# Retention output, attention output and the layer-A gate moved to token-major form, with a staged mix that transposes on TensorE; later turn-around for the conformer gate

A Trainium2 kernel in Tile, reviewed for correctness before it was run.

## The reference

~~~python
import jax, jax.numpy as jnp
from jax import lax
import numpy as np
D_MODEL = 2048
BATCH = 1
SEQ = 256
DEPTH = 2
N_RET_HEADS = 8
RET_HEAD_DIM = 128
RET_WIDTH = N_RET_HEADS * RET_HEAD_DIM
N_MLA_HEADS = 8
MLA_NOPE_DIM = 128
MLA_ROPE_DIM = 64
MLA_QK_DIM = MLA_NOPE_DIM + MLA_ROPE_DIM
MLA_V_DIM = 128
MLA_Q_RANK = 512
MLA_KV_RANK = 512
MLA_WIDTH = N_MLA_HEADS * MLA_V_DIM
MIX_WIDTH_A = RET_WIDTH + MLA_WIDTH
SPLIT_A = (RET_WIDTH, 2 * RET_WIDTH, 3 * RET_WIDTH,
           3 * RET_WIDTH + MLA_Q_RANK,
           3 * RET_WIDTH + MLA_Q_RANK + MLA_KV_RANK,
           3 * RET_WIDTH + MLA_Q_RANK + MLA_KV_RANK + MLA_ROPE_DIM)
IN_WIDTH_A = SPLIT_A[-1] + MIX_WIDTH_A
CONV_WIDTH = D_MODEL
CONV_KERNEL = 31
IN_WIDTH_C = 3 * CONV_WIDTH
CHUNK = 128
Q_BLOCK = 128
ROPE_BASE = 10000.0
EPS = 1e-6
N_EVEN = (DEPTH + 1) // 2
N_ODD = DEPTH // 2
kernel_name = 'hybrid_retention_mla_conformer'
def rms_norm(x, g):
    xf = x.astype(jnp.float32)
    y = xf * lax.rsqrt(jnp.mean(xf * xf, axis=-1, keepdims=True) + EPS)
    return (y * g.astype(jnp.float32)).astype(x.dtype)
def layer_norm(x, g, b):
    xf = x.astype(jnp.float32)
    mu = jnp.mean(xf, axis=-1, keepdims=True)
    xc = xf - mu
    y = xc * lax.rsqrt(jnp.mean(xc * xc, axis=-1, keepdims=True) + EPS)
    return (y * g.astype(jnp.float32) + b.astype(jnp.float32)).astype(x.dtype)
def rope(x, pos):
    d = x.shape[-1]
    inv = ROPE_BASE ** (-jnp.arange(0, d, 2, dtype=jnp.float32) / d)
    ang = pos.astype(jnp.float32)[..., None] * inv
    cos = jnp.cos(ang)[:, :, None, :]
    sin = jnp.sin(ang)[:, :, None, :]
    xf = x.astype(jnp.float32)
    x1, x2 = xf[..., : d // 2], xf[..., d // 2:]
    out = jnp.concatenate([x1 * cos - x2 * sin, x2 * cos + x1 * sin], axis=-1)
    return out.astype(x.dtype)
def retention_chunkwise(q, k, v):
    f32 = jnp.float32
    B, S, H, dk = q.shape
    dv = v.shape[-1]
    nc = S // CHUNK
    log_g = jnp.log1p(-(2.0 ** (-5.0 - jnp.arange(H, dtype=f32))))
    qc = q.astype(f32).reshape(B, nc, CHUNK, H, dk)
    kc = k.astype(f32).reshape(B, nc, CHUNK, H, dk) * (dk ** -0.5)
    vc = v.astype(f32).reshape(B, nc, CHUNK, H, dv)
    idx = jnp.arange(CHUNK, dtype=f32)
    rel = idx[:, None] - idx[None, :]
    causal = rel >= 0
    dmask = jnp.where(causal[None], jnp.exp(log_g[:, None, None] * jnp.where(causal, rel, 0.0)[None]), 0.0)
    scores = jnp.einsum('bnihd,bnjhd->bnhij', qc, kc) * dmask
    inner = jnp.einsum('bnhij,bnjhe->bnihe', scores, vc)
    to_end = jnp.exp(log_g[None, :] * (CHUNK - 1.0 - idx)[:, None])
    kv = jnp.einsum('bnjhd,jh,bnjhe->bnhde', kc, to_end, vc)
    chunk_decay = jnp.exp(log_g * CHUNK)[None, :, None, None]
    def step(state, kv_n):
        return chunk_decay * state + kv_n, state
    _, prev = lax.scan(step, jnp.zeros((B, H, dk, dv), f32), jnp.moveaxis(kv, 1, 0))
    prev = jnp.moveaxis(prev, 0, 1)
    from_start = jnp.exp(log_g[None, :] * (idx + 1.0)[:, None])
    cross = jnp.einsum('bnihd,ih,bnhde->bnihe', qc, from_start, prev)
    return (inner + cross).reshape(B, S, H, dv)
def causal_attention_blocked(q, k, v):
    f32 = jnp.float32
    B, S, H, d = q.shape
    dv = v.shape[-1]
    nb = S // Q_BLOCK
    scale = d ** -0.5
    kf = k.astype(f32)
    vf = v.astype(f32)
    qb = jnp.moveaxis(q.astype(f32).reshape(B, nb, Q_BLOCK, H, d), 1, 0)
    key_pos = jnp.arange(S)
    neg = jnp.finfo(f32).min
    def one_block(args):
        q_blk, bi = args
        s = jnp.einsum('bqhd,bkhd->bhqk', q_blk, kf) * scale
        q_pos = bi * Q_BLOCK + jnp.arange(Q_BLOCK)
        s = jnp.where((key_pos[None, :] <= q_pos[:, None])[None, None], s, neg)
        p = jax.nn.softmax(s, axis=-1)
        return jnp.einsum('bhqk,bkhe->bqhe', p, vf)
    out = lax.map(one_block, (qb, jnp.arange(nb)))
    return jnp.moveaxis(out, 0, 1).reshape(B, S, H, dv)
def layer_retention_mla(x, pos, norm_g, w_in, q_a_norm_g, w_q_b, kv_a_norm_g, w_kv_b,
                        q_norm_g, k_norm_g, ret_norm_g, w_out):
    B, S, _ = x.shape
    h = rms_norm(x, norm_g)
    proj = h @ w_in
    rq, rk, rv, cq, ckv, krope, gate = jnp.split(proj, list(SPLIT_A), axis=-1)
    rq = rope(rq.reshape(B, S, N_RET_HEADS, RET_HEAD_DIM), pos)
    rk = rope(rk.reshape(B, S, N_RET_HEADS, RET_HEAD_DIM), pos)
    rv = rv.reshape(B, S, N_RET_HEADS, RET_HEAD_DIM)
    ret = retention_chunkwise(rq, rk, rv)
    ret = rms_norm(ret, ret_norm_g.reshape(N_RET_HEADS, RET_HEAD_DIM)).reshape(B, S, RET_WIDTH)
    q = (rms_norm(cq, q_a_norm_g) @ w_q_b).reshape(B, S, N_MLA_HEADS, MLA_QK_DIM)
    kv = (rms_norm(ckv, kv_a_norm_g) @ w_kv_b).reshape(B, S, N_MLA_HEADS, MLA_NOPE_DIM + MLA_V_DIM)
    k_nope, v = kv[..., :MLA_NOPE_DIM], kv[..., MLA_NOPE_DIM:]
    k_rope = jnp.broadcast_to(krope[:, :, None, :], (B, S, N_MLA_HEADS, MLA_ROPE_DIM))
    k = jnp.concatenate([k_nope, k_rope], axis=-1)
    q = rms_norm(q, q_norm_g)
    k = rms_norm(k, k_norm_g)
    q = jnp.concatenate([q[..., :MLA_NOPE_DIM], rope(q[..., MLA_NOPE_DIM:], pos)], axis=-1)
    k = jnp.concatenate([k[..., :MLA_NOPE_DIM], rope(k[..., MLA_NOPE_DIM:], pos)], axis=-1)
    att = causal_attention_blocked(q, k, v).reshape(B, S, MLA_WIDTH)
    mix = jnp.concatenate([ret, att], axis=-1).astype(x.dtype) * jax.nn.silu(gate)
    return x + mix @ w_out
def layer_conformer_conv(x, norm_g, w_in, conv_w, conv_b, ln_g, ln_b, w_out):
    h = rms_norm(x, norm_g)
    a, b, gate = jnp.split(h @ w_in, 3, axis=-1)
    u = a * jax.nn.sigmoid(b)
    u = lax.conv_general_dilated(
        u, conv_w[:, None, :].astype(u.dtype), window_strides=(1,),
        padding=[(CONV_KERNEL - 1, 0)], dimension_numbers=('NWC', 'WIO', 'NWC'),
        feature_group_count=CONV_WIDTH) + conv_b
    u = jax.nn.silu(layer_norm(u, ln_g, ln_b))
    return x + (u * jax.nn.silu(gate)) @ w_out
def setup_inputs(seed: int = 0) -> dict:
    key = jax.random.key(seed)
    ks = jax.random.split(key, 24)
    f32 = jnp.float32
    def nrm(k, shape, scale):
        return jax.random.normal(k, shape, f32) * scale
    def gain(k, shape):
        return 1.0 + 0.02 * jax.random.normal(k, shape, f32)
    x = jax.random.normal(ks[0], (BATCH, SEQ, D_MODEL), f32)
    offs = jax.random.randint(ks[1], (BATCH, 1), 0, 1024, dtype=jnp.int32)
    positions = offs + jnp.arange(SEQ, dtype=jnp.int32)[None, :]
    E, O = N_EVEN, N_ODD
    return {
        'x': x,
        'positions': positions,
        'a_norm_g': gain(ks[2], (E, D_MODEL)),
        'a_w_in': nrm(ks[3], (E, D_MODEL, IN_WIDTH_A), D_MODEL ** -0.5),
        'a_q_a_norm_g': gain(ks[4], (E, MLA_Q_RANK)),
        'a_w_q_b': nrm(ks[5], (E, MLA_Q_RANK, N_MLA_HEADS * MLA_QK_DIM), MLA_Q_RANK ** -0.5),
        'a_kv_a_norm_g': gain(ks[6], (E, MLA_KV_RANK)),
        'a_w_kv_b': nrm(ks[7], (E, MLA_KV_RANK, N_MLA_HEADS * (MLA_NOPE_DIM + MLA_V_DIM)), MLA_KV_RANK ** -0.5),
        'a_q_norm_g': gain(ks[8], (E, MLA_QK_DIM)),
        'a_k_norm_g': gain(ks[9], (E, MLA_QK_DIM)),
        'a_ret_norm_g': gain(ks[10], (E, RET_WIDTH)),
        'a_w_out': nrm(ks[11], (E, MIX_WIDTH_A, D_MODEL), MIX_WIDTH_A ** -0.5),
        'c_norm_g': gain(ks[12], (O, D_MODEL)),
        'c_w_in': nrm(ks[13], (O, D_MODEL, IN_WIDTH_C), D_MODEL ** -0.5),
        'c_conv_w': nrm(ks[14], (O, CONV_KERNEL, CONV_WIDTH), CONV_KERNEL ** -0.5),
        'c_conv_b': 0.02 * jax.random.normal(ks[15], (O, CONV_WIDTH), f32),
        'c_ln_g': gain(ks[16], (O, CONV_WIDTH)),
        'c_ln_b': 0.02 * jax.random.normal(ks[17], (O, CONV_WIDTH), f32),
        'c_w_out': nrm(ks[18], (O, CONV_WIDTH, D_MODEL), CONV_WIDTH ** -0.5),
    }
def reference(x, positions, a_norm_g, a_w_in, a_q_a_norm_g, a_w_q_b, a_kv_a_norm_g, a_w_kv_b,
              a_q_norm_g, a_k_norm_g, a_ret_norm_g, a_w_out,
              c_norm_g, c_w_in, c_conv_w, c_conv_b, c_ln_g, c_ln_b, c_w_out):
    for layer in range(DEPTH):
        i = layer // 2
        if layer % 2 == 0:
            x = layer_retention_mla(x, positions, a_norm_g[i], a_w_in[i], a_q_a_norm_g[i], a_w_q_b[i],
                                    a_kv_a_norm_g[i], a_w_kv_b[i], a_q_norm_g[i], a_k_norm_g[i],
                                    a_ret_norm_g[i], a_w_out[i])
        else:
            x = layer_conformer_conv(x, c_norm_g[i], c_w_in[i], c_conv_w[i], c_conv_b[i],
                                     c_ln_g[i], c_ln_b[i], c_w_out[i])
    return x
_drawn_inputs = setup_inputs
def setup_inputs(seed=0):
    import zlib
    import numpy as np
    out = dict(_drawn_inputs(seed))
    spreads = {}
    factors = {'a_norm_g': 3.225,
     'a_q_a_norm_g': 8.0,
     'a_kv_a_norm_g': 8.0,
     'a_q_norm_g': 8.0,
     'a_k_norm_g': 8.0,
     'a_ret_norm_g': 20.629,
     'c_norm_g': 6.096,
     'c_conv_b': 11.728,
     'c_ln_g': 26.868,
     'c_ln_b': 26.642}
    for name, (base, spread) in spreads.items():
        noise = np.random.default_rng([zlib.crc32(name.encode()), seed]).standard_normal(out[name].shape)
        drawn = base * np.exp(spread * noise) if base else spread * noise
        out[name] = __import__('jax').numpy.asarray(drawn.astype(out[name].dtype))
    for name, factor in factors.items():
        out[name] = (out[name] * factor).astype(out[name].dtype)
    return out
~~~

## The kernel before

This version passed the check below.

Parts that the change does not touch are left out, as marked.

~~~python
from contextlib import ExitStack
import concourse.bass as bass
import concourse.bacc as bacc
import concourse.tile as tile
from concourse import mybir
F32 = mybir.dt.float32
F32R = mybir.dt.float32r
I32 = mybir.dt.int32
AF = mybir.ActivationFunctionType
ALU = mybir.AluOpType
AX = mybir.AxisListType
PSUM = bass.MemoryType.PSUM
P = 128
T = 256
D = 2048
KT = D // P
EPS = 1e-6
HEADS = 8
NOPE = 128
ROPE = 64
QK = NOPE + ROPE
SCALE = QK ** -0.5
TAPS = 31
RVC = 272
TAP_US = 0.396
TICK_US = 2.72
X1_US = 5.0
LN_LAG = 4.5
WARM = 9
ENG = {mybir.EngineType.PE, mybir.EngineType.Activation, mybir.EngineType.DVE}
MAGIC = 12582912.0
TWO_PI = 6.283185307179586
# ... lines 33 to 35 left out
HALF_PI = 1.5707963267948966
PI_LO = 3.1415925
CA = dict(g=0, invp=16, sgn=17, inv=18)
CA_N = 18 + 32
CB = dict(qa=0, kva=4, ret=8, qn=16, kn=17, cg=18, cb=34, lg=50, lb=66, qr=82, kr=146, cw=210)
CB_1 = 210
CB_N = CB_1 + KT * TAPS
def body(ctx, tc, a):
    nc = tc.nc
    act = nc.scalar.activation
    V = nc.vector
    G = nc.gpsimd
    wpool = ctx.enter_context(tc.tile_pool(name="wpool", bufs=1))
    spool = ctx.enter_context(tc.tile_pool(name="spool", bufs=1))
    cpool = ctx.enter_context(tc.tile_pool(name="cpool", bufs=1))
    tpool = ctx.enter_context(tc.tile_pool(name="tpool", bufs=6))
    mpool = ctx.enter_context(tc.tile_pool(name="mpool", bufs=2))
    psm = ctx.enter_context(tc.tile_pool(name="psm", bufs=4, space=PSUM))
    psx = ctx.enter_context(tc.tile_pool(name="psx", bufs=4, space=PSUM))
# ... lines 55 to 58 left out
    def slot(i, dt=F32):
        return spool.tile([P, 2048], dt, tag=f"s{i}", name=nm(f"s{i}"))
    def tmp(dt=F32):
        return tpool.tile([P, 512], dt, tag="t", name=nm("t"))
    def small(n=16):
        return mpool.tile([P, n], F32, tag=f"m{n}", name=nm("m"), bufs=8)
    def mmps():
        return psm.tile([P, 512], F32, tag="mm", name=nm("mm"))
    def auxps():
        return psx.tile([P, 512], F32, tag="aux", name=nm("aux"))
    def ts(out, in0, s1, s2, op0, op1, eng=None):
        (eng or V).tensor_scalar(out=out, in0=in0, scalar1=s1, scalar2=s2, op0=op0, op1=op1)
    def tt(out, in0, in1, op, eng=None):
        (eng or V).tensor_tensor(out=out, in0=in0, in1=in1, op=op)
    def stt(out, in0, s, in1, op0, op1):
        V.scalar_tensor_tensor(out=out, in0=in0, scalar=s, in1=in1, op0=op0, op1=op1)
    def two(ap):
        return ap.rearrange("p (a t) -> p a t", a=2)
    def both(ap, n=2):
        return ap.unsqueeze(1).broadcast_to((ap.shape[0], n, ap.shape[1]))
    clock = [0]
# ... lines 80 to 83 left out
    lanes = [[], []]
    def tick(mid=False):
        clock[0] += 0.5
        if conv_on[0] and not mid:
# ... lines 88 to 95 left out
    def seq(start, steps, per=1):
        for i, f in enumerate(steps):
            later(start + i // per, f)
    def flush():
        while any(e[2] is not None for e in due) or any(lanes):
            clock[0] = int(clock[0]) + 0.5
            tick()
    class Stream:
# ... lines 104 to 113 left out
        def dma_to(self, u):
            while self.dma_n < min(u + 1, len(self.units)):
# ... lines 116 to 118 left out
                r = wpool.tile([P, n], F32, tag="raw", name=nm("raw"), bufs=3)
                self.first = lambda: nc.sync.dma_start(r[:, 0:n // 2], ap[:, 0:n // 2])
                for f in self.before.get(i, ()):
                    f()
                h = n // 2 if i == 0 else 0
                nc.sync.dma_start(r[:, h:n], ap[:, h:n])
                self.raw[i] = r
# ... lines 126 to 130 left out
        def hi_to(self, j):
            while self.hi_n < min(j + 1, 2 * len(self.units)):
# ... lines 133 to 135 left out
                hi = wpool.tile([P, n], F32R, tag="whi", name=nm("whi"), bufs=5)
                act(hi[:, :], self.raw[u][:, h * n:(h + 1) * n], AF.Copy)
                self.hi[self.hi_n] = hi
                self.hi_n += 1
        def lo_to(self, j):
            while self.lo_n < min(j + 1, 2 * len(self.units)):
                u, h, n = self.part(self.lo_n)
                lo = wpool.tile([P, n], F32R, tag="wlo", name=nm("wlo"), bufs=4)
                tt(lo[:, :], self.raw[u][:, h * n:(h + 1) * n], self.hi[self.lo_n][:, :].bitcast(F32),
                   ALU.subtract, self.units[u][1])
                self.lo[self.lo_n] = lo
                self.lo_n += 1
        def half(self, u, h):
            j = 2 * u + h
            self.lo_to(j + 3)
            self.hi_to(j + 4)
            clock[0] = int(clock[0]) + 0.5
            tick()
            return self.hi[j], self.lo[j]
    st = Stream()
    def mm3(ps, l, r, start, stop):
        (lh, ll), (rh, rl) = l, r
        mm = nc.tensor.matmul
        mm(ps, lh, rh, start=start, stop=False, skip_group_check=True)
        mm(ps, lh, rl, start=False, stop=False, skip_group_check=True)
        mm(ps, ll, rh, start=False, stop=stop, skip_group_check=True)
    def rs_chain(out, src, dim):
        n = out.shape[1]
        pn = out.shape[0]
        def t():
            return tmp()[:pn, :n] if n > 16 else small()[:pn, :n]
        v = t()
        ts(v, src, 1.0 / dim, EPS, ALU.mult, ALU.add)
        y = t()
        act(y, v, AF.Ln)
        act(y, y, AF.Exp, scale=-0.5)
        q = t()
        stt(q, y, -0.5, y, ALU.mult, ALU.mult)
        tt(q, q, v, ALU.mult)
        stt(out, q, 1.5, y, ALU.add, ALU.mult)
    u_cq = [st.add(a["w_first"][u], V) for u in range(8)]
    u_ckv = [st.add(a["w_in"][i], V) for i in range(4)]
    u_rv = [[st.add(a["w_rv"][2 * c + h], V) for h in range(2)] for c in range(4)]
    u_qk, u_b = {}, {}
    for h in range(HEADS):
        u_qk[h] = [st.add(a["w_in"][4 + 2 * h + i], V) for i in range(2)]
        if h < 7:
            u_b[h] = st.add(a["w_qb"][h] if h < 3 else a["w_kvb"][(2, 3, 0, 1)[h - 3]], V)
    u_gate = [st.add(a["w_in"][20 + i], V) for i in range(16)]
    u_out = [st.add(a["w_out"][i], V) for i in range(16)]
    u_ab = [st.add(a["c_in"][i], V if i < 4 else G) for i in range(32)]
    u_cg = [st.add(a["c_in"][32 + i], G if i < 14 else V) for i in range(16)]
    u_co1 = [st.add(a["c_out1"][i], V) for i in range(8)]
    u_co2 = [st.add(a["c_out2"][i], V) for i in range(8)]
    ca = cpool.tile([P, CA_N], F32, name="ca")
    cb = cpool.tile([P, CB_N], F32, name="cb")
    ident = cpool.tile([P, P], F32, name="ident")
    amask = cpool.tile([P, T], F32, name="amask")
    ones = cpool.tile([P, P], F32, name="ones")
    posi = slot(11, I32)
    G.memset(ones[:, :], 1.0)
    ones_r = cpool.tile([P, P], F32R, name="ones_r")
    nc.scalar.dma_start(ca[:, :], a["ca"])
    nc.scalar.preload_act_table_set("silu_and_others")
    act(ones_r[:, :], ones[:, :], AF.Copy)
    warm = auxps()
    for _ in range(WARM):
        nc.tensor.matmul(warm[:, 0:P], ones[:, :], ones[:, :], start=True, stop=True)
    xr = [slot(0), slot(1)]
    xh = [slot(2, F32R), slot(3, F32R)]
    xl = [slot(4, F32R), slot(5, F32R)]
    def kk(tiles, k):
        return tiles[k // 8][:, (k % 8) * T:(k % 8 + 1) * T]
    dmask = slot(10)
    def x_load(q):
        nc.sync.dma_start(xr[q // 4][:, (q % 4) * 512:(q % 4 + 1) * 512], a["x"][:, q * 512:(q + 1) * 512])
    def consts(what):
        if what == 0:
            nc.sync.dma_start(posi[:, 0:T + 2], a["pos"])
            nc.sync.dma_start(cb[:, 0:CB_1], a["cb"][:, 0:CB_1])
        elif what == 1:
            nc.sync.dma_start(dmask[:, :], a["dmask"])
        elif what == 2:
            nc.sync.dma_start(ident[:, :], a["ident"])
            nc.sync.dma_start(amask[:, :], a["amask"])
        else:
            nc.sync.dma_start(cb[:, CB_1:CB_N], a["cb"][:, CB_1:CB_N])
    def x_first():
        for k in range(2):
            nc.sync.dma_start(xr[0][:, k * T:(k + 1) * T], a["x"][:, k * T:(k + 1) * T])
            if k == 0:
                st.first()
    st.before[u_cq[0]] = [x_first]
    for q in range(1, 8):
        st.before[u_cq[q]] = [lambda q=q: x_load(q)]
    st.before[u_ckv[0]] = [lambda: consts(0)]
    st.before[u_rv[2][0]] = [lambda: consts(1)]
    st.before[u_rv[3][0]] = [lambda: consts(2)]
    st.before[u_rv[3][1]] = [lambda: consts(3)]
    def x_split(q):
        st.dma_to(q)
        for k in range(2 * q, 2 * q + 2):
            g = ca[:, k:k + 1]
            act(kk(xh, k), kk(xr, k), AF.Copy, scale=g)
            stt(kk(xl, k), kk(xr, k), g, kk(xh, k).bitcast(F32), ALU.mult, ALU.subtract)
            if k < 2:
                st.hi_to(k)
                st.lo_to(k)
    R = cpool.tile([P, T], F32, tag="R", name="R")
    e0 = cpool.tile([P, 1280], F32, tag="e", name="e0")
    Rt = cpool.tile([P, 2], F32, name="Rt")
# ... lines 247 to 270 left out
    def kgroup(units, ncols, nk, rhs, hook=None, bank=mmps):
# ... lines 272 to 294 left out
        return banks
    def pair(us, rhs):
        ps = mmps()
        for k in range(KT):
# ... lines 299 to 306 left out
    def half_of(tiles, t):
        return [v[:, t * P:(t + 1) * P] for v in tiles]
    def chunk(us, lhs, done=None):
        ps = [mmps(), mmps()]
        for k in range(KT):
# ... lines 312 to 325 left out
        return ps
    def xrhs(k):
        return kk(xh, k), kk(xl, k)
    ch = slot(7, F32R)
    cl = slot(8, F32R)
    rc = cpool.tile([P, 4], F32, name="rc")
# ... lines 332 to 346 left out
    def latent(banks, which):
        base = 1024 * which
        c = craw[0]
        sums = []
        def scale():
            for b in range(2):
                tt(two(c[:, base + 512 * b:base + 512 * b + 512]), two(banks[b][:, :]), both(R[:, :]), ALU.mult)
# ... lines 354 to 371 left out
    NA = T + 64
# ... lines 373 to 411 left out
    def norm_x():
        lnexp()
        bcast_rs(R[:, :], sq[:, 0:T], D)
        token_cols(Rt[:, :], sq[:, 0:T], D)
        craw.append(slot(6))
        latent(cq, 0)
# ... lines 418 to 420 left out
    later(19, rope_tables)
    ckv = [pair(u_ckv[0:2], xrhs), pair(u_ckv[2:4], xrhs)]
    latent(ckv, 1)
    vret = slot(9)
    for c in range(4):
        pst = [mmps(), mmps()]
        for uh in range(2):
            for h in range(2):
                hi, lo = st.half(u_rv[c][uh], h)
                for i in range(4):
                    k = uh * 8 + h * 4 + i
                    w = slice(i * RVC, (i + 1) * RVC)
                    rh, rl = xrhs(k)
                    for t in range(2):
                        tk = slice(t * P, (t + 1) * P)
                        mm3(pst[t][:, :RVC], (rh[:, tk], rl[:, tk]), (hi[:, w], lo[:, w]), k == 0, k == KT - 1)
        for t in range(2):
            n = RVC if c < 3 else 208
            act(vret[:, t * 1024 + c * RVC:t * 1024 + c * RVC + n], pst[t][:, 0:n], AF.Copy, scale=Rt[:, t:t + 1])
            if c == 3:
                act(krope[:, t, :], pst[t][:, 208:272], AF.Copy, scale=Rt[:, t:t + 1])
    ksq = cpool.tile([P, 2], F32, name="ksq")
    for t in range(2):
        m = tmp()
        act(m[:, 128:192], krope[:, t, :], AF.Square, accum_out=ksq[:, t:t + 1])
        tt(m[:, 0:64], krope[:, t, :], rt[:, 1, t, 0, :], ALU.mult)
        tt(m[:, 64:96], krope[:, t, 32:64], rt[:, 1, t, 1, 0:32], ALU.mult)
        tt(m[:, 96:128], krope[:, t, 0:32], rt[:, 1, t, 1, 32:64], ALU.mult)
        tt(kbase[:, t, :], m[:, 0:64], m[:, 64:128], ALU.add)
    retn = slot(13)
    ring = slot(1)
    def ret_rope(h, ps):
        m1 = ring[:, (h % 2) * 512:(h % 2) * 512 + 512]
        m2 = tmp()
        tt(two(m1), two(ps[:, :]), both(cosR), ALU.mult)
        tt(two(m2[64:128, :]), two(ps[0:64, :]), both(sinR[0:64, :]), ALU.mult)
        tt(two(m2[0:64, :]), two(ps[64:128, :]), both(sinR[64:128, :]), ALU.mult)
        tt(m1, m1, m2[:, :], ALU.add)
        return m1
    def ret_scores(h, m1):
        sps = auxps()
        nc.tensor.matmul(sps[:, 0:T], m1[:, T:T + P], m1[:, 0:T], start=True, stop=True)
        nc.tensor.matmul(sps[:, T:T + P], m1[:, T + P:2 * T], m1[:, P:T], start=True, stop=True)
        s = ring[:, 1024 + (h % 2) * 512:1024 + (h % 2) * 512 + 384]
        tt(s[:, 0:T], sps[:, 0:T], dmask[:, h * T:(h + 1) * T], ALU.mult)
        tt(s[:, T:T + P], sps[:, T:T + P], dmask[:, h * T:h * T + P], ALU.mult)
        later(3, lambda: ret_out(h, s))
    rbank = [None]
    def ret_out(h, s):
        if h % 2 == 0:
            rbank[0] = auxps()
        rps = rbank[0]
        o = (h % 2) * T
        nc.tensor.matmul(rps[:, o:o + T], vret[:, h * P:(h + 1) * P], s[:, 0:T], start=True, stop=False)
        nc.tensor.matmul(rps[:, o + P:o + T], vret[:, 1024 + h * P:1024 + (h + 1) * P], s[:, T:T + P], start=False, stop=True)
        if h % 2 == 1:
            sqr, hi, lo = tmp(), tmp(F32R), tmp(F32R)
            act(sqr[:, :], rps[:, :], AF.Square)
            act(hi[:, :], sqr[:, :], AF.Copy)
            tt(lo[:, :], sqr[:, :], hi[:, :].bitcast(F32), ALU.subtract)
            later(1.5, lambda: ret_norm(h - 1, rps, hi, lo))
    def ret_norm(h0, rps, hi, lo):
        rr = tmp()
        ps = auxps()
        nc.tensor.matmul(ps[:, :], ones_r[:, :], hi[:, :], start=True, stop=False)
        nc.tensor.matmul(ps[:, :], ones_r[:, :], lo[:, :], start=False, stop=True)
        rs_chain(rr[:, :], ps[:, :], P)
        for i in range(2):
            h = h0 + i
            stt(retn[:, h * T:(h + 1) * T], rps[:, i * T:(i + 1) * T], cb[:, CB["ret"] + h:CB["ret"] + h + 1],
                rr[:, i * T:(i + 1) * T], ALU.mult, ALU.mult)
    vm = slot(11)
    qkr = slot(12)
    qT = slot(14)
    kT = []
    rT = slot(6)
    gt = []
    def krz(h):
        t = rT if h < 4 else gt[-1]
        return t[:, 1024 + (h % 4) * T:1024 + (h % 4 + 1) * T]
    def bproj(u, base):
        pst = [mmps(), mmps()]
        for h in range(2):
            hi, lo = st.half(u, h)
            for i in range(2):
                k = 2 * h + i
                w = slice(i * 512, (i + 1) * 512)
                for t in range(2):
                    sl = slice(base + k * T + t * P, base + k * T + (t + 1) * P)
                    mm3(pst[t][:, :], (ch[:, sl], cl[:, sl]), (hi[:, w], lo[:, w]), k == 0, k == 3)
        return pst
    def evac_tok(dst, off, pst, which):
        for t in range(2):
            o = t * 1024 + off if which != 2 else t * 512
            r = rc[:, 2 * (which == 1) + t:2 * (which == 1) + t + 1]
            act(dst[:, o:o + 512], pst[t][:, :], AF.Copy, scale=r)
    def head_norm(which, t, nope):
        n0 = nope[:, t * 1024:(t + 1) * 1024]
        out = qkr[:, 1024 * which + t * 512:1024 * which + (t + 1) * 512]
        o3 = out.rearrange("p (h d) -> p h d", h=8)
        ssum = small()
        r = small()
        def per_head(ap, n):
            return ap.unsqueeze(2).broadcast_to((P, 8, n))
        def sums():
            for b in range(2):
                m = tmp()
                act(m[:, :], n0[:, b * 512:(b + 1) * 512], AF.Square)
                V.tensor_reduce(out=ssum[:, 4 * b:4 * b + 4], in_=m[:, :].rearrange("p (h d) -> p h d", h=4), axis=AX.X, op=ALU.add)
            if which == 0:
                m = tmp()
                act(m[:, :], out, AF.Square)
                V.tensor_reduce(out=ssum[:, 8:16], in_=m[:, :].rearrange("p (h d) -> p h d", h=8), axis=AX.X, op=ALU.add)
        def chain():
            if which == 0:
                tt(ssum[:, 0:8], ssum[:, 0:8], ssum[:, 8:16], ALU.add)
            else:
                V.tensor_scalar(out=ssum[:, 0:8], in0=ssum[:, 0:8], scalar1=ksq[:, t:t + 1], scalar2=None, op0=ALU.add)
            rs_chain(r[:, 0:8], ssum[:, 0:8], QK)
        def scale():
            n3 = n0.rearrange("p (h d) -> p h d", h=8)
            tt(n3, n3, per_head(r[:, 0:8], NOPE), ALU.mult)
            if which == 0:
                tt(o3, o3, per_head(r[:, 0:8], ROPE), ALU.mult)
            else:
                tt(o3, both(kbase[:, t, :], 8), per_head(r[:, 0:8], ROPE), ALU.mult)
        def rotate():
            m1 = tmp()
            m2 = tmp()
            a3 = m1[:, :].rearrange("p (h d) -> p h d", h=8)
            b3 = m2[:, :].rearrange("p (h d) -> p h d", h=8)
# ... lines 552 to 555 left out
        return [sums, chain, scale] + ([rotate] if which == 0 else [])
    def transpose_nope(which, dst, nope, hp):
        ps = auxps()
        for i in range(2):
# ... lines 560 to 585 left out
    for h in range(HEADS):
        m1 = ret_rope(h, pair(u_qk[h], xrhs))
        later(4, lambda h=h, m1=m1: ret_scores(h, m1))
        if h < 3:
            pst = bproj(u_b[h], 0)
            if h < 2:
                evac_tok(nope, h * 512, pst, 0)
            else:
                evac_tok(qkr, 0, pst, 2)
                heads_to_features(0, qT, nope)
        elif h < 7:
            pst = bproj(u_b[h], 1024)
            if h < 5:
                evac_tok(vm, (h - 3) * 512, pst, 1)
            else:
                if h == 5:
                    nope = slot(0)
                evac_tok(nope, (h - 5) * 512, pst, 1)
                if h == 6:
                    kT.append(slot(7))
                    gt.append(slot(8))
                    for i in range(HEADS):
                        b = 1 - i % 2
                        G.memset(krz(i)[64 * b:64 * b + 64, :], 0.0)
                    heads_to_features(1, kT[0], nope)
    att = []
    asl = []
    def att_scores(h):
        sps = auxps()
        ro = (h // 2) * T
        qn = qT[:, h * T:(h + 1) * T]
        kn = kT[0][:, h * T:(h + 1) * T]
        qr = rT[:, ro:ro + T]
        kr = krz(h)
        mm = nc.tensor.matmul
        mm(sps[:, 0:P], qn[:, 0:P], kn[:, 0:P], start=True, stop=False)
        mm(sps[:, 0:P], qr[:, 0:P], kr[:, 0:P], start=False, stop=True)
        mm(sps[:, P:384], qn[:, P:T], kn, start=True, stop=False)
        mm(sps[:, P:384], qr[:, P:T], kr, start=False, stop=True)
        s = asl[0][:, (h % 3) * 384:(h % 3 + 1) * 384]
        mx = small()
        cols = [(0, P), (P, 384)]
        for t in range(2):
            c0, c1 = cols[t]
            V.tensor_tensor_reduce(out=s[:, c0:c1], in0=sps[:, c0:c1], in1=amask[:, T - (c1 - c0):T], scale=1.0, scalar=-3.0e38,
                                   op0=ALU.add, op1=ALU.max, accum_out=mx[:, t:t + 1])
        V.tensor_scalar(out=mx[:, 2:4], in0=mx[:, 0:2], scalar1=-SCALE, scalar2=None, op0=ALU.mult)
        for t in range(2):
            c0, c1 = cols[t]
            act(s[:, c0:c1], s[:, c0:c1], AF.Exp, bias=mx[:, 2 + t:3 + t], scale=SCALE, accum_out=mx[:, 4 + t:5 + t])
        later(1, lambda: att_scale(h, s, mx, cols))
    def att_scale(h, s, mx, cols):
        V.reciprocal(mx[:, 6:8], mx[:, 4:6])
        for t in range(2):
            c0, c1 = cols[t]
            V.tensor_scalar(out=s[:, c0:c1], in0=s[:, c0:c1], scalar1=mx[:, 6 + t:7 + t], scalar2=None, op0=ALU.mult)
        later(2, lambda: att_transpose(h, s))
    def att_transpose(h, s):
        pt = auxps()
        for i in range(3):
            nc.tensor.transpose(pt[:, i * P:(i + 1) * P], s[:, i * P:(i + 1) * P], ident[:, :])
        pT = asl[0][:, 1152 + (h % 2) * 384:1152 + (h % 2 + 1) * 384]
        act(pT, pt[:, 0:384], AF.Copy)
        later(2, lambda: att_out(h, pT))
    def att_out(h, pT):
        ops = auxps()
        nc.tensor.matmul(ops[:, 0:T], vm[:, h * P:(h + 1) * P], pT[:, 0:T], start=True, stop=False)
        nc.tensor.matmul(ops[:, P:T], vm[:, 1024 + h * P:1024 + (h + 1) * P], pT[:, T:384], start=False, stop=True)
        if h == 0:
            att.append(slot(1))
        act(att[0][:, h * T:(h + 1) * T], ops[:, 0:T], AF.Copy)
    ATT0 = 9
    LAST = ATT0 + 2 * HEADS - 1
    def att_start():
        asl.append(slot(10))
        for h in range(HEADS):
            later(2 * h, lambda h=h: att_scores(h))
        later(2 * HEADS - 1, mix_start)
        later(2 * HEADS + 4, att_end)
    gt.insert(0, slot(0))
    mh, ml, x1 = [], [], []
    state = dict(gates=0, limit=0, mixed=0)
    def mix_start():
        mh.append(slot(9, F32R))
        ml.append(slot(12, F32R))
        nc.scalar.preload_act_table_set("silu_and_others")
        state["limit"] = 4
        mix_next()
    def att_end():
        mh.append(slot(10, F32R))
        ml.append(slot(7, F32R))
        x1.extend([slot(14), slot(11)])
        for i in range(2):
            G.dma_start(x1[i][:, :], a["xt"][:, i * 2048:(i + 1) * 2048])
        state["limit"] = 8
    def mix_next():
        j = state["mixed"]
        if j < min(state["limit"], state["gates"]):
            state["mixed"] += 1
            mix(2 * j, 2)
        if state["mixed"] < 7:
            later(1, mix_next)
    def mix(k, n):
        src = retn if k < 8 else att[0]
        sl = slice((k % 8) * T, (k % 8 + n) * T)
        m = tmp()[:, 0:n * T]
        g = gt[k // 8][:, sl]
        act(g, g, AF.Silu)
        tt(m, src[:, sl], g, ALU.mult)
        act(mh[k // 8][:, sl], m, AF.Copy)
        tt(ml[k // 8][:, sl], m, mh[k // 8][:, sl].bitcast(F32), ALU.subtract)
    later(ATT0, att_start)
    for j in range(8):
        o = (j % 4) * 512
        ps = pair(u_gate[2 * j:2 * j + 2], xrhs)
        if j == 7:
            while state["mixed"] < 7:
                clock[0] = int(clock[0]) + 0.5
                tick()
        tt(two(gt[j // 4][:, o:o + 512]), two(ps[:, :]), both(R[:, :]), ALU.mult)
        if j < 7:
            state["gates"] = j + 1
        else:
            mix(14, 2)
    flush()
    def mrhs(k):
        return kk(mh, k), kk(ml, k)
    yh = [slot(2, F32R), slot(3, F32R)]
    yl = [slot(4, F32R), slot(5, F32R)]
    e1 = cpool.tile([P, 1280], F32, tag="e", name="e1")
    R1 = cpool.tile([P, T], F32, tag="R", name="R1")[:, 0:2]
    def cg(k):
        return cb[:, CB["cg"] + k:CB["cg"] + k + 1]
    ssq = small()
    def x1_square(c):
        if c == 3:
            lnexp()
        for t in range(2):
            m = tmp()
            act(m[:, :], x1[t][:, c * 512:(c + 1) * 512], AF.Square, accum_out=ssq[:, 4 * t + c:4 * t + c + 1])
    def x1_turn(c):
        for b in range(2):
            ps = auxps()
            f = 4 * c + 2 * b
            for i in range(2):
                for t in range(2):
                    nc.tensor.transpose(ps[:, i * T + t * P:i * T + (t + 1) * P], x1[t][:, (f + i) * P:(f + i + 1) * P], ident[:, :])
            later(0.5, lambda f=f, ps=ps: y_hi(f, ps))
            later(1, lambda f=f, ps=ps: y_lo(f, ps))
    def y_hi(f, ps):
        for i in range(2):
            act(kk(yh, f + i), ps[:, i * T:(i + 1) * T], AF.Copy, scale=cg(f + i))
    def y_lo(f, ps):
        for i in range(2):
            stt(kk(yl, f + i), ps[:, i * T:(i + 1) * T], cg(f + i), kk(yh, f + i).bitcast(F32), ALU.mult, ALU.subtract)
    for c in range(4):
        ps = chunk(u_out[4 * c:4 * c + 4], mrhs)
        for t in range(2):
            xs = x1[t][:, c * 512:(c + 1) * 512]
# ... lines 745 to 747 left out
    def norm_x1():
        s = small()
        V.tensor_reduce(out=s[:, 0:2], in_=ssq[:, 0:8].rearrange("p (t c) -> p t c", t=2), axis=AX.X, op=ALU.add)
        rs_chain(R1[:, :], s[:, 0:2], D)
        nc.scalar.preload_act_table_set("sigmoid_and_others")
    def yrhs(k):
        return kk(yh, k), kk(yl, k)
    UP = TAPS - 1 + T
    upt = [slot(13), slot(9), slot(10)]
    def upad(c, lo, n):
        o = (c % 7) * UP + lo
        return upt[c // 7][:, o:o + n]
    for c in range(16):
# ... lines 761 to 766 left out
    def conv_ops(c):
        w = CB["cw"] + c * TAPS
        d = accs[c][:, 0:T]
        def first(acc, i):
            act(acc, upad(c, i, T), AF.Identity, bias=cb[:, CB["cb"] + c:CB["cb"] + c + 1], scale=cb[:, w + i:w + i + 1])
        def tap(i, acc):
            return lambda: stt(acc, upad(c, i, T), cb[:, w + i:w + i + 1], acc, ALU.mult, ALU.add)
# ... lines 774 to 785 left out
    K = e1[:, 1024:1280]
# ... lines 787 to 790 left out
    def ds(c):
        return kk(dd, c)
    def centre(c, src):
        tt(ds(c), src, K, ALU.subtract)
        spend(0.36)
# ... lines 796 to 914 left out
    def conv_fin(c):
        ps = accs[c]
        if c < 2:
            later(0.5, lambda: act(ds(c), ps[:, 0:T], AF.Copy))
            if c == 1:
                later(1.5, shift)
                freed.update((0, 1))
        else:
            centre_when(c, ps)
    def centre_when(c, ps):
        if shifted[0]:
            centre(c, ps[:, 0:T])
            freed.add(c)
        else:
            later(1, lambda: centre_when(c, ps))
    def glu(j, ps):
        sg = [tmp(), tmp()]
        for t in range(2):
            act(sg[t][:, 0:T], ps[t][:, T:512], AF.Sigmoid, scale=R1[:, t:t + 1])
        def product():
            for t in range(2):
                stt(sg[t][:, T:512], ps[t][:, 0:T], R1[:, t:t + 1], sg[t][:, 0:T], ALU.mult, ALU.mult)
            spend(0.84)
        def turned():
            for i in range(2):
                for t in range(2):
                    nc.tensor.transpose(ps[0][:, i * T + t * P:i * T + (t + 1) * P], sg[t][:, T + i * P:T + (i + 1) * P], ident[:, :])
        def place():
            for i in range(2):
                act(upad(2 * j + i, TAPS - 1, T), ps[0][:, i * T:(i + 1) * T], AF.Copy)
        lag = 1.5 if j == 0 else 3
        later(0.5, product)
        later(lag, turned)
        later(lag + 0.5, place)
        for i in range(2):
            later(lag + 1, lambda c=2 * j + i: conv_add(c))
    def conv_add(c):
        if c > 3 and c - 4 not in freed:
            later(0.5, lambda: conv_add(c))
            return
        accs[c] = auxps()
        lanes[c % 2].extend(conv_ops(c))
    later(1, norm_x1)
    conv_on[0] = pace
    for j in range(8):
        glu(j, chunk(u_ab[4 * j:4 * j + 4], yrhs))
    cgt = [slot(6), slot(1)]
    def gate(c, ps):
        g = [tmp(), tmp()]
        for t in range(2):
            act(g[t][:, :], ps[t][:, :], AF.Silu, scale=R1[:, t:t + 1])
        def turned():
            for i in range(4):
                for t in range(2):
                    nc.tensor.transpose(ps[i // 2][:, (i % 2) * T + t * P:(i % 2) * T + (t + 1) * P], g[t][:, i * P:(i + 1) * P], ident[:, :])
        def place():
            for b in range(2):
                o = (c % 2) * 1024 + b * 512
                act(cgt[c // 2][:, o:o + 512], ps[b][:, :], AF.Copy)
            gates[0] = 2 * c + 2
        later(1, turned)
        later(1.5, place)
    for c in range(4):
        ps = chunk(u_cg[4 * c:4 * c + 4], yrhs)
        def gate_when(c=c, ps=ps):
            if held and not ln_done[0]:
                held[0].append(lambda: gate(c, ps))
            else:
                gate(c, ps)
        later(0.5, gate_when)
    while not ln_done[0]:
        clock[0] = int(clock[0]) + 0.5
        tick()
    conv_on[0] = None
    def zrhs(k):
        z_need(k)
        return kk(zh, k), kk(zl, k)
    def store(c, t, ps, n):
        for i in range(n):
            w = 512 // n
            o = c * 512 + i * w
            xs = x1[t][:, o:o + w]
            tt(xs, ps[:, i * w:(i + 1) * w], xs, ALU.add)
            nc.sync.dma_start(a["out"][:, t * D + o:t * D + o + w], xs)
    banks = [auxps() for _ in range(4)]
    for k in range(KT):
        hi, lo = st.half(u_co1[k // 2], k % 2)
        l = zrhs(k)
        for t in range(2):
            for c in range(2):
                w = slice(c * 512, (c + 1) * 512)
                mm3(banks[2 * c + t][:, :], half_of(l, t), (hi[:, w], lo[:, w]), k == 0, k == KT - 1)
            if t == 0:
                tick(True)
    for i in range(4):
        store(i // 2, i % 2, banks[i][:, :], 1)
    for c in range(2):
        us = u_co2[4 * c:4 * c + 4]
        if c == 0:
            ps = chunk(us, zrhs)
            for t in range(2):
                store(2, t, ps[t], 1)
        else:
            chunk(us, zrhs, lambda t, ps: store(3, t, ps, 1 + t))
def layout(i):
    import numpy as np
    f = np.float32
    A = lambda n: np.asarray(i[n])
    o = {}
    def feat(v):
        return v.reshape(-1, P).T
    def duo(w):
        k, n = w.shape
        return np.ascontiguousarray(w.reshape(2, k // P // 2, P, n // 256, 256).transpose(3, 0, 2, 1, 4)).reshape(n // P, P, -1)
    def kmaj(w, nk):
        k, n = w.shape
        return np.ascontiguousarray(w.reshape(k // P // nk, nk, P, n).transpose(0, 2, 1, 3)).reshape(k // P // nk, P, nk * n)
    def chunks(w, c):
        k, n = w.shape
        return np.ascontiguousarray(w.reshape(k // P, P, n // c, c).transpose(2, 1, 0, 3))
    def wide(w):
        k, n = w.shape
        return np.ascontiguousarray(w.reshape(4, 4, P, n // 512, 512).transpose(3, 0, 2, 1, 4)).reshape(n // 128, P, 2048)
    x = A("x")[0]
    o["xt"] = x.reshape(2, P, D).transpose(1, 0, 2).reshape(P, -1)
    o["x"] = np.ascontiguousarray(x.T.reshape(KT, P, T).transpose(1, 0, 2)).reshape(P, -1)
    pos = A("positions")[0]
    o["pos"] = np.concatenate([np.broadcast_to(pos[None, :], (P, T)), pos.reshape(2, P).T], 1)
    w = A("a_w_in")[0]
    rq, rk, rv, cq, ckv, kr, gate = np.split(w, [1024, 2048, 3072, 3584, 4096, 4160], axis=1)
    o["w_first"] = kmaj(cq, 2)
    qk = np.stack([rq.reshape(D, HEADS, P), rk.reshape(D, HEADS, P)], 2).reshape(D, -1)
    o["w_in"] = duo(np.concatenate([ckv, qk, gate], 1))
    o["w_rv"] = chunks(np.concatenate([rv, kr], 1), RVC).reshape(4, P, 2, -1).transpose(0, 2, 1, 3).reshape(8, P, -1)
    qb = A("a_w_q_b")[0].reshape(512, HEADS, QK)
    qb = np.concatenate([qb[:, :, :NOPE].reshape(512, -1), qb[:, :, NOPE:].reshape(512, -1)], 1)
    o["w_qb"] = chunks(qb, 512).reshape(3, P, -1)
    kvb = A("a_w_kv_b")[0].reshape(512, HEADS, 2 * P)
    kvb = np.concatenate([kvb[:, :, :P].reshape(512, -1), kvb[:, :, P:].reshape(512, -1)], 1)
    o["w_kvb"] = chunks(kvb, 512).reshape(4, P, -1)
    o["w_out"] = wide(A("a_w_out")[0])
    cw = A("c_w_in")[0]
    ca_, cb_, cg_ = np.split(cw, 3, axis=1)
    ab = np.stack([ca_.reshape(D, 8, T), cb_.reshape(D, 8, T)], 2).reshape(D, -1)
    o["c_in"] = wide(np.concatenate([ab, cg_], 1))
    co = A("c_w_out")[0]
    o["c_out1"] = kmaj(co[:, :1024], 2)
    o["c_out2"] = wide(co[:, 1024:])
    def inv(d):
        e = -np.arange(0, d, 2, dtype=f) / f(d)
        return np.power(10000.0, e.astype(np.float64)).astype(f)
    def rows(v):
        return np.broadcast_to(v[None, :], (P, v.shape[0]))
    i128 = inv(P)
    sgn = np.concatenate([np.ones(64, f), -np.ones(64, f)])
    o["ca"] = np.concatenate([feat(A("a_norm_g")[0]), np.concatenate([i128, i128])[:, None], sgn[:, None], rows(inv(64))], 1)
    qn, kn = A("a_q_norm_g")[0], A("a_k_norm_g")[0]
    cwt = A("c_conv_w")[0].T.reshape(KT, P, TAPS).transpose(1, 0, 2).reshape(P, -1)
    o["cb"] = np.concatenate([feat(A("a_q_a_norm_g")[0]), feat(A("a_kv_a_norm_g")[0]), feat(A("a_ret_norm_g")[0]),
                              qn[:P, None], kn[:P, None], feat(A("c_norm_g")[0]), feat(A("c_conv_b")[0]),
                              feat(A("c_ln_g")[0]), feat(A("c_ln_b")[0]), rows(qn[P:]), rows(kn[P:]), cwt], 1)
    o["ident"] = np.eye(P, dtype=f)
    tri = np.where(np.arange(P)[None, :] <= np.arange(P)[:, None], 0.0, -1e30).astype(f)
    o["amask"] = np.concatenate([np.zeros((P, P), f), tri], 1)
    lg = np.log1p(-(2.0 ** (-5.0 - np.arange(HEADS))))
    rel = (np.arange(T)[None, :] - np.arange(P)[:, None]).astype(np.float64)
# ... lines 1081 to 1083 left out
def kernel(**inputs):
    import numpy as np
    from concourse.bass_utils import run_bass_kernel_spmd
    arrays = layout(inputs)
    nc = bacc.Bacc("TRN2", target_bir_lowering=False, num_devices=1)
    aps = {}
    feeds = {}
    for name, v in arrays.items():
        t = nc.dram_tensor(f"in_{name}", v.shape, mybir.dt.from_np(v.dtype), kind="ExternalInput").ap()
        feeds[f"in_{name}"] = v
        aps[name] = t
    aps["out"] = nc.dram_tensor("out0", (P, KT * T), F32, kind="ExternalOutput").ap()
# ... lines 1096 to 1103 left out
~~~

## The change

The change makes retention and attention produce [token, feature] tiles by swapping the stationary and moving operands. The per-head norm of retention then becomes a free-axis reduction with a [P, 4] chain, instead of two ones-matmuls and a 512-wide chain. The layer-A gate is projected with `chunk` on weights laid out by `wide`, and is evacuated with the per-token scale `Rt`. The product with the gate is formed token-major, transposed on TensorE, given the retention gain per feature and split into high and low parts. These five short stages overlap the gate and output projections, and `mrhs` forces any stage that is late, so the `flush` goes away.

~~~diff
--- before.py
+++ after.py
@@ -180,9 +180,9 @@
     for h in range(HEADS):
         u_qk[h] = [st.add(a["w_in"][4 + 2 * h + i], V) for i in range(2)]
         if h < 7:
             u_b[h] = st.add(a["w_qb"][h] if h < 3 else a["w_kvb"][(2, 3, 0, 1)[h - 3]], V)
-    u_gate = [st.add(a["w_in"][20 + i], V) for i in range(16)]
+    u_gate = [st.add(a["w_gate"][i], V) for i in range(16)]
     u_out = [st.add(a["w_out"][i], V) for i in range(16)]
     u_ab = [st.add(a["c_in"][i], V if i < 4 else G) for i in range(32)]
     u_cg = [st.add(a["c_in"][32 + i], G if i < 14 else V) for i in range(16)]
     u_co1 = [st.add(a["c_out1"][i], V) for i in range(8)]
@@ -469,27 +469,24 @@
     def ret_out(h, s):
         if h % 2 == 0:
             rbank[0] = auxps()
         rps = rbank[0]
-        o = (h % 2) * T
-        nc.tensor.matmul(rps[:, o:o + T], vret[:, h * P:(h + 1) * P], s[:, 0:T], start=True, stop=False)
-        nc.tensor.matmul(rps[:, o + P:o + T], vret[:, 1024 + h * P:1024 + (h + 1) * P], s[:, T:T + P], start=False, stop=True)
+        o = (h % 2) * P
+        v0, v1 = vret[:, h * P:(h + 1) * P], vret[:, 1024 + h * P:1024 + (h + 1) * P]
+        nc.tensor.matmul(rps[:, o:o + P], s[:, 0:P], v0, start=True, stop=True)
+        nc.tensor.matmul(rps[:, T + o:T + o + P], s[:, P:T], v0, start=True, stop=False)
+        nc.tensor.matmul(rps[:, T + o:T + o + P], s[:, T:T + P], v1, start=False, stop=True)
         if h % 2 == 1:
-            sqr, hi, lo = tmp(), tmp(F32R), tmp(F32R)
+            sqr = tmp()
             act(sqr[:, :], rps[:, :], AF.Square)
-            act(hi[:, :], sqr[:, :], AF.Copy)
-            tt(lo[:, :], sqr[:, :], hi[:, :].bitcast(F32), ALU.subtract)
-            later(1.5, lambda: ret_norm(h - 1, rps, hi, lo))
-    def ret_norm(h0, rps, hi, lo):
-        rr = tmp()
-        ps = auxps()
-        nc.tensor.matmul(ps[:, :], ones_r[:, :], hi[:, :], start=True, stop=False)
-        nc.tensor.matmul(ps[:, :], ones_r[:, :], lo[:, :], start=False, stop=True)
-        rs_chain(rr[:, :], ps[:, :], P)
-        for i in range(2):
-            h = h0 + i
-            stt(retn[:, h * T:(h + 1) * T], rps[:, i * T:(i + 1) * T], cb[:, CB["ret"] + h:CB["ret"] + h + 1],
-                rr[:, i * T:(i + 1) * T], ALU.mult, ALU.mult)
+            later(1, lambda: ret_norm(h // 2, rps, sqr))
+    def ret_norm(hp, rps, sqr):
+        r = small()
+        rr = small()
+        V.tensor_reduce(out=r[:, 0:4], in_=sqr[:, :].rearrange("p (c d) -> p c d", c=4), axis=AX.X, op=ALU.add)
+        rs_chain(rr[:, 0:4], r[:, 0:4], P)
+        tt(retn[:, hp * 512:(hp + 1) * 512].rearrange("p (c d) -> p c d", c=4), rps[:, :].rearrange("p (c d) -> p c d", c=4),
+           rr[:, 0:4].unsqueeze(2).broadcast_to((P, 4, P)), ALU.mult)
     vm = slot(11)
     qkr = slot(12)
     qT = slot(14)
     kT = []
@@ -648,10 +645,12 @@
         act(pT, pt[:, 0:384], AF.Copy)
         later(2, lambda: att_out(h, pT))
     def att_out(h, pT):
         ops = auxps()
-        nc.tensor.matmul(ops[:, 0:T], vm[:, h * P:(h + 1) * P], pT[:, 0:T], start=True, stop=False)
-        nc.tensor.matmul(ops[:, P:T], vm[:, 1024 + h * P:1024 + (h + 1) * P], pT[:, T:384], start=False, stop=True)
+        v0, v1 = vm[:, h * P:(h + 1) * P], vm[:, 1024 + h * P:1024 + (h + 1) * P]
+        nc.tensor.matmul(ops[:, 0:P], pT[:, 0:P], v0, start=True, stop=True)
+        nc.tensor.matmul(ops[:, P:T], pT[:, P:T], v0, start=True, stop=False)
+        nc.tensor.matmul(ops[:, P:T], pT[:, T:384], v1, start=False, stop=True)
         if h == 0:
             att.append(slot(1))
         act(att[0][:, h * T:(h + 1) * T], ops[:, 0:T], AF.Copy)
     ATT0 = 9
@@ -681,35 +680,62 @@
     def mix_next():
         j = state["mixed"]
         if j < min(state["limit"], state["gates"]):
             state["mixed"] += 1
-            mix(2 * j, 2)
-        if state["mixed"] < 7:
+            mix_run(j, 0)
+        if state["mixed"] < 8:
             later(1, mix_next)
-    def mix(k, n):
-        src = retn if k < 8 else att[0]
-        sl = slice((k % 8) * T, (k % 8 + n) * T)
-        m = tmp()[:, 0:n * T]
-        g = gt[k // 8][:, sl]
-        act(g, g, AF.Silu)
-        tt(m, src[:, sl], g, ALU.mult)
-        act(mh[k // 8][:, sl], m, AF.Copy)
-        tt(ml[k // 8][:, sl], m, mh[k // 8][:, sl].bitcast(F32), ALU.subtract)
+    mix_at = [0] * 8
+    mix_t = {}
+    def mix_do(j):
+        s = mix_at[j]
+        mix_at[j] += 1
+        if s == 0:
+            for t in range(2):
+                g = gt[t][:, j * T:(j + 1) * T]
+                act(g, g, AF.Silu)
+        elif s == 1:
+            mix_t[j] = tmp()
+            m = mix_t[j][:, :].rearrange("p (t h d) -> p t h d", t=2, h=2)
+            for t in range(2):
+                g = gt[t][:, j * T:(j + 1) * T].rearrange("p (h d) -> p h d", h=2)
+                if j < 4:
+                    src = retn[:, j * 512 + t * T:j * 512 + (t + 1) * T].rearrange("p (h d) -> p h d", h=2)
+                else:
+                    src = att[0][:, (j - 4) * 512:(j - 3) * 512].rearrange("p (h t d) -> p h t d", h=2, t=2)[:, :, t, :]
+                tt(m[:, t], src, g, ALU.mult)
+        elif s == 2:
+            m = mix_t[j]
+            ps = mix_t[j] = auxps()
+            for i in range(2):
+                for t in range(2):
+                    nc.tensor.transpose(ps[:, i * T + t * P:i * T + (t + 1) * P], m[:, t * T + i * P:t * T + (i + 1) * P], ident[:, :])
+        else:
+            ps = mix_t[j]
+            for i in range(2):
+                k = 2 * j + i
+                g = cb[:, CB["ret"] + k:CB["ret"] + k + 1] if j < 4 else 1.0
+                p = ps[:, i * T:(i + 1) * T]
+                if s == 3:
+                    act(kk(mh, k), p, AF.Copy, scale=g)
+                else:
+                    stt(kk(ml, k), p, g, kk(mh, k).bitcast(F32), ALU.mult, ALU.subtract)
+    def mix_run(j, s):
+        if mix_at[j] == s:
+            mix_do(j)
+            if s < 4:
+                later(0.5, lambda: mix_run(j, s + 1))
     later(ATT0, att_start)
-    for j in range(8):
-        o = (j % 4) * 512
-        ps = pair(u_gate[2 * j:2 * j + 2], xrhs)
-        if j == 7:
-            while state["mixed"] < 7:
-                clock[0] = int(clock[0]) + 0.5
-                tick()
-        tt(two(gt[j // 4][:, o:o + 512]), two(ps[:, :]), both(R[:, :]), ALU.mult)
-        if j < 7:
-            state["gates"] = j + 1
-        else:
-            mix(14, 2)
-    flush()
+    for c in range(4):
+        ps = chunk(u_gate[4 * c:4 * c + 4], xrhs)
+        for t in range(2):
+            act(gt[t][:, c * 512:(c + 1) * 512], ps[t][:, :], AF.Copy, scale=Rt[:, t:t + 1])
+        state["gates"] = 2 * c + 2
     def mrhs(k):
+        j = k // 2
+        while mix_at[j] < 5:
+            assert state["gates"] > j and state["limit"] > j
+            mix_do(j)
         return kk(mh, k), kk(ml, k)
     yh = [slot(2, F32R), slot(3, F32R)]
     yl = [slot(4, F32R), slot(5, F32R)]
     e1 = cpool.tile([P, 1280], F32, tag="e", name="e1")
@@ -971,10 +997,10 @@
             for b in range(2):
                 o = (c % 2) * 1024 + b * 512
                 act(cgt[c // 2][:, o:o + 512], ps[b][:, :], AF.Copy)
             gates[0] = 2 * c + 2
-        later(1, turned)
-        later(1.5, place)
+        later(2.5, turned)
+        later(3, place)
     for c in range(4):
         ps = chunk(u_cg[4 * c:4 * c + 4], yrhs)
         def gate_when(c=c, ps=ps):
             if held and not ln_done[0]:
@@ -1043,9 +1069,10 @@
     w = A("a_w_in")[0]
     rq, rk, rv, cq, ckv, kr, gate = np.split(w, [1024, 2048, 3072, 3584, 4096, 4160], axis=1)
     o["w_first"] = kmaj(cq, 2)
     qk = np.stack([rq.reshape(D, HEADS, P), rk.reshape(D, HEADS, P)], 2).reshape(D, -1)
-    o["w_in"] = duo(np.concatenate([ckv, qk, gate], 1))
+    o["w_in"] = duo(np.concatenate([ckv, qk], 1))
+    o["w_gate"] = wide(gate)
     o["w_rv"] = chunks(np.concatenate([rv, kr], 1), RVC).reshape(4, P, 2, -1).transpose(0, 2, 1, 3).reshape(8, P, -1)
     qb = A("a_w_q_b")[0].reshape(512, HEADS, QK)
     qb = np.concatenate([qb[:, :, :NOPE].reshape(512, -1), qb[:, :, NOPE:].reshape(512, -1)], 1)
     o["w_qb"] = chunks(qb, 512).reshape(3, P, -1)
~~~

## The check

The check is the build for the chip, then a run in the instruction-level simulator with its race detector on. The run must end, and the outputs must be finite and agree with the reference within bounds. The ways it can end:

A. it passes
B. a data race: two accesses to the same memory (SBUF, PSUM or DRAM) that nothing orders, a PSUM bank conflict among them
C. a semaphore race: a wait that different increments can meet, or an increment or clear that is not ordered with a wait and can change what the wait sees
D. deadlock or hang: instructions wait on each other for ever, whether the build finds the cycle, the simulator stops, or the run times out
E. NaN or inf turns up in an output or on the way
F. wrong values: finite, but they differ from the reference by more than the check allows
G. a read of memory that was never written or still holds another tile's data, or an access out of bounds
H. the build refuses the kernel: no space, an operand or instruction that the hardware rules do not allow, or a check of the builder such as low-precision accumulation
I. the chip stops the program with an error

## The review, before the run

**Retention bank.** `s` holds k0×q in columns 0:256 and k1×q1 in 256:384. The three matmuls therefore give q0 = s[:,0:P]ᵀv0 and q1 = s[:,P:T]ᵀv0 + s[:,T:T+P]ᵀv1, which is right. The column is t·256 + (h%2)·128 + d, so two heads fill all 512 columns before `Square` reads them. A `start=True` clears written bits over the whole bank (the Trainium skill, PSUM page). No group is open when another starts: the first closes at once, and the second is followed directly by its accumulate. Same-tile bank accesses keep program order.

**Retention norm.** `c=4` in the reduction is (t, head), matching the write `hp * 512 + t*256 + hh*128`. `rs_chain` with n = 4 uses small tiles. `ret_norm` touches five, not all live together, and `head_norm` keeps about two to four, so the eight slots suffice. The gain dropped here returns in the mix as `cb[:, CB["ret"] + k]` for k = 2j+i, which is the head number.

**Attention.** `pT` holds k0×q0, k0×q1 and k1×q1, and the new operands match. `att` is h·256 + t·128 + d, and the mix reads it as `(h t d)` and picks t. Safe.

**Gate weights.** `w_in` now has (512+2048)/128 = 20 units, and the highest index is 4+14+1 = 19. `wide(gate)` gives 16 units of 4 k × 512, as `chunk` already consumes for `u_out`. `gt[t]` is 2048 wide and the scale `Rt[:, t:t+1]` is per token. The unit count is unchanged, so the `st.before` indices hold.

**gt[1] shared with krz.** Heads 4–7 of the rope keys sit in columns 1024:2048 of slot 8. A gate chunk takes 8 halves, so the writes come at ticks 8, 16, 24 and 32. `att_scores(h)` runs at 9+2h. Heads 4 and 5 are read at 17 and 19, before the write at 24 to 1024:1536. Heads 6 and 7 are read at 21 and 23, before the write at 32. `gt[0]` in slot 0 is first written at 8, against 4 before, so the old `nope` has more time.

**Mix schedule without the flush.** `mix_start` comes at 24 and the last `att_out` at 28. `att_end` at 29 supplies `mh[1]`, `ml[1]` and limit 8. j = 0..3 need only `retn`, done by about tick 8. j = 6 waits for gates = 8 after tick 32. The output projection needs k = 12 near tick 39, and `mrhs` completes a late stage itself. Both of its asserts hold by then. `if mix_at[j] == s` stops a stale queued stage from running twice.

**Mix slots and stages.** The aux bank lives from stage 2 to stage 4, so about two or three are live beside a short attention bank, with four slots. That stays within the four slots, so a wait for a slot closes no cycle. The `tmp` tile is dead after the transposes. The transposes put head i at `i * T + t * P`, which is feature-major as `kk(mh, k)` needs. The split reads one PSUM operand, and F32R tiles are written by the rounding instruction as elsewhere.

**Slot reuse after the flush.** Slots 13, 1, 0 and 8 get new owners only from the conformer phase on, long after stage 1 of the last mix. Slots 9, 12, 10 and 7 have their last old access traced before the mix's first write.

**Least trust.** The conformer gate now places at +3 instead of +1.5, and the body of `z_need` is not shown. If every gate were held until the layer norm ends, k = 0 would come before the place. That would already have held at +1.5, and `gates[0]` exists to be tested. Gates 2 and 3 are needed 8 or more ticks later. The two `tmp` tiles held longer wait for transposes that depend on finished Silu work and that, in the manual schedule, also stand behind the TensorE work traced before them.

**Numerics.** The sum of squares is now plain fp32, and gain after the product is algebraically the same.

Chances: A 86%, B 1%, C 1%, D 4%, E 1%, F 3%, G 2%, H 2%, I 0%.
Forecast: A

## The result

The version passed the check. It also gave the right result on a Trainium2 chip.

## Which parts matter

Each of these was run through the same check:

- the change without its part at lines 184 to 184 (from `u_gate = [st.add(a["w_in"][20 + i], V) for i in range(16)]`) of the kernel before: was refused by the build ("IndexError: index 20 for dimension 0 is out of range [0, 20) for [20, 128, 2048]. Note bass does not support negative indexing. /   line 1126, in kernel: body(ctx, tc, aps) /   line 184, in body: u_gate = [st.add(a["w_in"][20 + i], V) for i in range(16)]")
- the change without its part at lines 473 to 491 (from `o = (h % 2) * T`) of the kernel before: gave wrong values ("output 0 (1, 256, 2048): relative error 7.624e+00 (under 2e-2 is asked for); farthest at (0, 9, 1463): 3263.843017578125 for -150.69503784179688")
- the change without its part at lines 652 to 653 (from `nc.tensor.matmul(ops[:, 0:T], vm[:, h * P:(h + 1) * P], pT[:, 0:T], st`) of the kernel before: gave wrong values ("output 0 (1, 256, 2048): relative error 7.107e-01 (under 2e-2 is asked for); farthest at (0, 46, 1760): 365.7828674316406 for 42.89105987548828")

## Why

The version moves three producers and one consumer to a [token, feature] layout together. It holds because all four agree. The runs with a part left out show this for retention and attention; the run with the old `u_gate` line stops at the build, on a unit index.

**Weights.** `o["w_in"] = duo(np.concatenate([ckv, qk], 1))` has 512 + 2048 columns, which gives 20 units. The largest index still used is 4 + 2·7 + 1 = 19. Restoring the old `u_gate` line asked for index 20, and the build refused it: "index 20 for dimension 0 is out of range [0, 20) for [20, 128, 2048]".

**Retention.** With `s` as the stationary operand, the result is [query, d] at column t·256 + (h%2)·128. `ret_norm` copies that order into `retn`, and stage 1 reads `j * 512 + t * T`. The gain is a per-feature value, so it waits until after the transpose, as `cb[:, CB["ret"] + k:CB["ret"] + k + 1]`. Restoring the old part gave a relative error of 7.624. The old code leaves features on partitions, and it also applies a gain that the mix applies again. Each sub-block is 128×128 in either orientation, so no shape check can object. How much of the error each cause brings was not run.

**Attention.** `att_out` writes h·256 + t·128 + d, and the mix reads it through `"p (h t d) -> p h t d"`. Restoring the old operand order, which leaves each block as [feature, token], gave a relative error of 0.7107.

**PSUM groups.** In `ret_out` the `start=True, stop=False` matmul is followed directly by its accumulating partner in the same columns. By the Trainium skill's PSUM page, a start clears written bits over the bank but leaves the data, so closed results beside it survive. On the chip, placing another group's start on the same bank between the two would make the third matmul overwrite instead of add (not run).

**Shared columns of `gt[1]`.** `krz(4)` to `krz(7)` live in columns 1024:2048, which the new gate loop also fills. Scores are queued at ticks 9 + 2h, so heads 4 to 7 are read at 17, 19, 21 and 23. The gate writes columns 1024:1536 after tick 24 and 1536:2048 after tick 32. Starting attention six ticks later would put head 5's read at tick 25, behind the overwrite in code order, and give finite wrong scores (not run).

**Mix without the flush.** `state["gates"]` reaches 8 after tick 32. Pieces 6 and 7 then start at about ticks 33 and 34 and take two ticks each, while the projection asks for k = 12 near tick 39. `while mix_at[j] < 5` completes a late stage before its operand is used, and `if mix_at[j] == s` makes the stale queued stage do nothing. Without that guard a queued call for a forced piece would run the low-part `stt` again (not run).

**Banks.** A mix bank is open from stage 2 to stage 4, one tick. `att_scores`, `att_transpose` and `att_out` each read their bank in the function that fills it. About two mix banks and one attention bank are therefore open at once, of four. `x1_turn` also takes aux banks, but its first call follows the first output chunk, by which time the pieces are done.

**Not settled.** No run isolates the staged mix or the new delays `later(2.5, turned)` and `later(3, place)`. `z_need`, `later` and the inside of `chunk` are left out, so the tick counts assume one tick per `st.half` and delays counted from the current tick. The pass shows that these places work together. It does not show their margins.

## On a chip

A simulator pass alone leaves real timing open; the result states that this version also gave the right result on a Trainium2 chip, which settles correctness for that run. In the changed PSUM groups the first matmul on each column range carries `start=True`, so by the Trainium skill's PSUM page they do not add onto bits left by an earlier kernel. Whether the change is faster is not shown.

## The review in hindsight

The forecast was right. The deciding step was following one layout through its producer, its store and the mix's read, for retention and attention separately, including where the dropped gain returns: "The gain dropped here returns in the mix". The two runs that restored an old producer failed with wrong values, as that reading implies. The unit count, "20 units, and the highest index is 4+14+1 = 19", matches the refused build exactly.

The tick count for `gt[1]` against `krz` was also the right suspicion to close with numbers, because a late read there would be finite and silent.

Two flaws are real but small. "Both of its asserts hold by then" speaks of two asserts where `mrhs` has one with two conditions. The argument about the conformer gate, that a held gate "would already have held at +1.5", does not show that +3 is safe, since a longer delay can cross a deadline that a shorter one met. The lines that would decide it are left out, and the review named it as the place to trust least.

## What to carry to other kernels

When the operands of a matmul are swapped so that a result changes orientation, follow every reader of that buffer: square 128×128 blocks pass all shape checks, and the runs here with one producer left in the old form gave finite wrong values. Check that each per-feature or per-token factor is applied exactly once, and along the axis that holds its features or tokens at that point. When a packed weight array is split, count its units against the largest index still in use. When a loop is regrouped, recount when each piece of a shared buffer is overwritten against its last read.
